# A change to a kernel

A Trainium2 kernel in raw Bass. Each change is traced through the code before it is run; then its result is given, and at the end why.

## The inputs

From the reference program:

~~~python
D_MODEL = 1024
BATCH = 1
SEQ = 256
DEPTH = 1
N_MEM = 256
ROPE_THETA = 10000.0
EPS = 1e-6
MAX_POS_OFFSET = 4096
NEG = -1e30
FORCE = 1e9
GLA_HEADS = 4
GLA_DK = D_MODEL // 2 // GLA_HEADS
GLA_DV = D_MODEL // GLA_HEADS
GLA_RANK = 16
GLA_TAU = 16.0
GLA_CHUNK = 64
NSA_HEADS = 16
NSA_KV_HEADS = 4
NSA_GROUP = NSA_HEADS // NSA_KV_HEADS
NSA_HD = D_MODEL // NSA_HEADS
CMP_LEN = 32
CMP_STRIDE = 16
CMP_HIDDEN = 256
SLC_BLOCK = 64
SLC_TOPN = 16
WINDOW = 512
NSA_Q_BLOCK = 64
N_NSA_BRANCH = 3
MEM_HEADS = 4
MEM_HD = D_MODEL // MEM_HEADS
N_BRANCH = 3
BRANCH_WIDTH = D_MODEL
SPLITS = (
    GLA_HEADS * GLA_DK,
    GLA_HEADS * GLA_DK,
    GLA_HEADS * GLA_DV,
    GLA_RANK,
    GLA_HEADS * GLA_DV,
    NSA_HEADS * NSA_HD,
    6 * NSA_KV_HEADS * NSA_HD,
    NSA_HEADS * N_NSA_BRANCH,
    NSA_HEADS * NSA_HD,
    MEM_HEADS * MEM_HD,
    MEM_HEADS * MEM_HD,
    N_BRANCH * D_MODEL,
)
D_IN = sum(SPLITS)
kernel_name = "hybrid_gla_nsa_memory_gated_block"
~~~

The reference program's inputs, by name, type and shape:

~~~text
x: float32 [1, 256, 1024]
mem: float32 [1, 256, 1024]
positions: int32 [1, 256]
norm_gain: float32 [1, 1024]
mem_norm_gain: float32 [1, 1024]
w_in: float32 [1, 1024, 11840]
w_gla_alpha: float32 [1, 16, 512]
b_gla_alpha: float32 [1, 512]
gla_out_norm: float32 [1, 256]
nsa_q_norm: float32 [1, 64]
nsa_k_norm: float32 [1, 3, 64]
pe_cmp_k: float32 [1, 32, 64]
pe_cmp_v: float32 [1, 32, 64]
w_cmp_k1: float32 [1, 32, 64, 256]
w_cmp_k2: float32 [1, 256, 64]
w_cmp_v1: float32 [1, 32, 64, 256]
w_cmp_v2: float32 [1, 256, 64]
w_mem_kv: float32 [1, 1024, 2048]
mem_q_norm: float32 [1, 256]
mem_k_norm: float32 [1, 256]
w_branch: float32 [1, 3, 1024, 1024]
w_out: float32 [1, 1024, 1024]
~~~

## The kernel

This version passes the check below. Parts that the changes do not touch are left out, as marked.

~~~python
from contextlib import ExitStack
import numpy as np
import concourse.bass as bass
from concourse import mybir
P = 128
SEQ, D, MEM = 256, 1024, 256
NT = SEQ // P
KB = D // P
NCOL = 512
GH, DK, DV, RANK, TAU, CHUNK = 4, 128, 256, 16, 16.0, 64
NH, NKV, HD = 16, 4, 64
HALF = HD // 2
NCMP, CSTRIDE, CLEN, CHID = 15, 16, 32, 256
NP_ = 16
MH, MHD = 4, 256
EPS, NEG = 1e-6, -1e30
SPLITS = (GH * DK, GH * DK, GH * DV, RANK, GH * DV, NH * HD, 6 * NKV * HD, NH * 3, NH * HD, MH * MHD, MH * MHD, 3 * D)
COL = [sum(SPLITS[:i]) for i in range(len(SPLITS))]
# ... lines 19 to 25 left out
MAGIC = 1.5 * 2.0 ** 23
F32, F32R, BF16 = mybir.dt.float32, mybir.dt.float32r, mybir.dt.bfloat16
U8, I32 = mybir.dt.uint8, mybir.dt.int32
ALU = mybir.AluOpType
ACT = mybir.ActivationFunctionType
AX = mybir.AxisListType.X
# ... lines 32 to 39 stand in the diff
PIECES["cmp0"] = PIECES["cmp1"] = 2
TICK_OF = {}
TICKS = []
for _j in JOBS:
    TICK_OF[_j] = len(TICKS)
    TICKS += [(_j, s) for s in range(PIECES[_j])]
NTICK = len(TICKS)
GEMMS = [j for j in JOBS]
# ... lines 48 to 65 stand in the diff
            at("act", T + t, "kv_square", b, t)
            at("dve", T + t, "kv_rope", b, t)
            at("act", T + t, "kv_rstd", b, t)
            at("pool", T + t, "kv_finish", b, t)
            at("pe", T + t + 1, "k_turn", b, t)
            at("act", T + t + 1, "k_turned", b, t)
    for t in range(NT):
# ... lines 73 to 79 stand in the diff
            at("act", T, "q_square", i, t)
            at("dve", T, "q_rope", i, t)
            at("pool", T, "q_finish", i, t)
            at("pe", T + t + 1, "q_turn", i, t)
            at("act", T + t + 1, "q_turned", i, t)
    at("act", end["nq1"] + 2, "q_rstd")
    T = end["small"]
    at("act", T, "small_out")
    at("dve", T, "gates")
    for kind in range(2):
        T = end[f"cmp{kind}"]
        at("act", T, "cmp_gelu", kind)
        at("pe", T + 1, "cmp_turn", kind)
        at("dve", T + 1, "cmp_turned", kind)
    T = end["cmp1"] + 1
    at("pe", T + 1, "kc")
    at("dve", T + 1, "kc_out")
    at("pool", T + 1, "vc_spread")
    at("pe", T + 2, "vc")
    at("dve", T + 2, "vc_out")
    for t in range(NT):
        at("pe", T + 2 + t, "cs", t)
        at("dve", T + 2 + t, "cs_max", t)
        at("act", T + 2 + t, "cs_exp", t)
# ... lines 104 to 121 stand in the diff
        at("pe", T + n + 2, "p_turn", *key)
# ... lines 123 to 129 stand in the diff
    for job in ("gq0", "gk0"):
        at("act", end[job], "gqk_out", job)
    for i in range(2):
        for t in range(NT):
# ... lines 134 to 140 stand in the diff
        at("dve", T + 1 + z, "z_min", z)
    at("act", T + 3, "z_log")
    at("dve", T + 3, "cumsum")
    T = max(nsa_end, end["gg1"]) + 1
    at("act", T, "chunk_exp_q")
    at("dve", T, "chunk_k")
# ... lines 147 to 149 left out
    T = T + 2
    for n, lv in enumerate(levels):
        L = T + 2 * n
        if lv not in ("diag", "chunk"):
            at("dve", L - 2, "level_diff", lv)
            if lv != "tiles":
                at("act", L - 2, "level_exp", lv)
                at("dve", L - 1, "level_k", lv)
                at("pool", L - 1, "level_q", lv)
# ... lines 159 to 161 left out
    T = T + 2 * len(levels)
# ... lines 163 to 165 left out
        at("dve", T + n, "go_out", n // 2, n % 2)
    gla_end = T + 4
    for i in range(2):
        for t in range(NT):
            at("act", end[f"ng{i}"], "silu", f"ng{i}", t)
            at("dve", end[f"ng{i}"], "nsa_gate", i, t)
# ... lines 172 to 178 stand in the diff
                at("act", end[f"mg{c}{i}"], "merge", c, i, t)
                at("dve", end[f"z{c}{i}"] + t // 2, "mix", c, i, t)
                if c != "b":
                    at("pool" if c != "m" else "dve", end[f"z{c}{i}"] + t // 2, "mix_add", c, i, t)
    T = end["mg1"] + 4
    for t in range(NT):
# ... lines 185 to 188 left out
    T = end["za1"] - 2
# ... lines 190 to 207 left out
    T = end["mv1"]
    for n in range(4):
        key = (n % 2, n // 2)
        at("pe", T + n, "ms", *key)
        at("dve", T + n, "ms_max", *key)
        at("act", T + n, "ms_exp", *key)
        at("pe", T + n + 1, "mp_turn", *key)
        at("dve", T + n + 1, "mp_turned", *key)
        at("pe", T + n + 2, "mo", *key)
        at("dve", T + n + 2, "mo_out", *key)
# ... lines 218 to 225 left out
    return {e: [sorted(tick, key=lambda item: URGENCY.get((e, item[0]), 0)) for tick in ticks]
            for e, ticks in plan.items()}
PLAN = make_plan()
def keys_of(engine, step):
    return [key for tick in PLAN[engine] for s, key in tick if s == step]
class Signal:
    def __init__(self, sem, keys, per=1):
        self.sem, self.per = sem, per
        self.place = {k: n for n, k in enumerate(keys)}
    def of(self, *key, part=None):
        return self.place[key] * self.per + (self.per if part is None else part + 1)
# ... lines 237 to 246 left out
RING_STEPS = ("vec_turn", "xt_turn", "k_turn", "vc_turn", "q_turn", "cmp_turn", "kc", "vc", "cs",
              "cs_turn", "s", "p_turn", "z", "level", "go", "y_turn", "mt_turn", "mq_sum",
              "mk_sum", "ms", "mp_turn", "mo")
def ring_plan():
    uses = [("vec_turn", ())] + [("xt_turn", (g,)) for g in range(4)]
    uses += [(s, k) for tick in PLAN["pe"] for s, k in tick if s in RING_STEPS]
    bank = {use: RING_BANKS[n % len(RING_BANKS)] for n, use in enumerate(uses)}
    before = {use: uses[n - len(RING_BANKS)] if n >= len(RING_BANKS) else None for n, use in enumerate(uses)}
    return bank, before
def layer(nc, x, mem, positions, norm_gain, mem_norm_gain, w_in, w_gla_alpha, b_gla_alpha, gla_out_norm,
# ... lines 257 to 260 left out
    with ctx:
        def sb(name, shape, dt=F32):
            return ctx.enter_context(nc.sbuf_tensor(name, shape, dt))
        def sem(name):
            return ctx.enter_context(nc.semaphore(name))
        raw = sb("raw", [P, RAW_SLOTS, 4, NCOL])
        whi = sb("whi", [P, SPLIT_SLOTS, 2 * NCOL], F32R)
        wlo = sb("wlo", [P, SPLIT_SLOTS, 2 * NCOL], F32R)
# ... lines 269 to 353 left out
        rsq = sb("rsq", [P, NT, NH])
# ... lines 355 to 370 left out
        msum = sb("msum", [P, NT, MH])
        ps = ctx.enter_context(nc.psum_tensor("ps", [P, 8, 512], F32))
        x_in = [sem(f"x_in{t}") for t in range(NT)]
        vec_in, small_in, mem_in = sem("vec_in"), sem("small_in"), sem("mem_in")
        raw_in = [sem(f"raw_in{i}") for i in range(RAW_SLOTS)]
        small_w = sem("small_w")
# ... lines 377 to 387 stand in the diff
        out_units = [k[:3] for tick in PLAN["pe"] for s, k in tick if s == "o" or (s == "pv" and k[3] == 0)]
        k_turn_done = Signal(sem("k_turn_done"), keys_of("pe", "k_turn"))
        vc_turn_done = Signal(sem("vc_turn_done"), keys_of("pe", "vc_turn"))
        q_turn_done = Signal(sem("q_turn_done"), keys_of("pe", "q_turn"))
        cmp_turn_done = Signal(sem("cmp_turn_done"), keys_of("pe", "cmp_turn"))
        kc_done = Signal(sem("kc_done"), keys_of("pe", "kc"))
# ... lines 394 to 410 left out
        kv_square_done = Signal(sem("kv_square_done"), keys_of("act", "kv_square"))
        kv_rstd_done = Signal(sem("kv_rstd_done"), keys_of("act", "kv_rstd"))
        k_turned_done = Signal(sem("k_turned_done"), keys_of("act", "k_turned"))
        vc_turned_done = Signal(sem("vc_turned_done"), keys_of("act", "vc_turned"))
        q_square_done = Signal(sem("q_square_done"), keys_of("act", "q_square"))
        q_turned_done = Signal(sem("q_turned_done"), keys_of("act", "q_turned"))
        q_rstd_done = Signal(sem("q_rstd_done"), keys_of("act", "q_rstd"))
        small_out_done = Signal(sem("small_out_done"), keys_of("act", "small_out"))
        cmp_gelu_done = Signal(sem("cmp_gelu_done"), keys_of("act", "cmp_gelu"))
        cs_exp_done = Signal(sem("cs_exp_done"), keys_of("act", "cs_exp"))
        s_exp_done = Signal(sem("s_exp_done"), keys_of("act", "s_exp"))
# ... lines 422 to 439 left out
        kv_rope_done = Signal(sem("kv_rope_done"), keys_of("dve", "kv_rope"))
        q_rope_done = Signal(sem("q_rope_done"), keys_of("dve", "q_rope"))
        gates_done = Signal(sem("gates_done"), keys_of("dve", "gates"))
        cmp_turned_done = Signal(sem("cmp_turned_done"), keys_of("dve", "cmp_turned"))
        kc_out_done = Signal(sem("kc_out_done"), keys_of("dve", "kc_out"))
        vc_out_done = Signal(sem("vc_out_done"), keys_of("dve", "vc_out"))
        cs_max_done = Signal(sem("cs_max_done"), keys_of("dve", "cs_max"))
        cs_sum_done = Signal(sem("cs_sum_done"), keys_of("dve", "cs_sum"))
        cs_turned_done = Signal(sem("cs_turned_done"), keys_of("dve", "cs_turned"))
        s_max_done = Signal(sem("s_max_done"), keys_of("dve", "s_max"))
        p_turned_done = Signal(sem("p_turned_done"), keys_of("dve", "p_turned"))
        o_out_done = Signal(sem("o_out_done"), keys_of("dve", "o_out"))
# ... lines 452 to 473 left out
        kv_finish_done = Signal(sem("kv_finish_done"), keys_of("pool", "kv_finish"))
        q_finish_done = Signal(sem("q_finish_done"), keys_of("pool", "q_finish"))
        cmp_blocks_done = Signal(sem("cmp_blocks_done"), keys_of("pool", "cmp_blocks"), per=4)
        vc_spread_done = Signal(sem("vc_spread_done"), keys_of("pool", "vc_spread"), per=4)
        gla_gain_done = Signal(sem("gla_gain_done"), keys_of("pool", "gla_gain"))
        level_q_done = Signal(sem("level_q_done"), keys_of("pool", "level_q"))
# ... lines 480 to 484 left out
        kv_sum_done = Signal(sem("kv_sum_done"), keys_of("dve", "kv_rope"))
        q_sum_done = Signal(sem("q_sum_done"), keys_of("dve", "q_rope"))
        x_norm_done = Signal(sem("x_norm_done"), [(0,), (1,)])
        xt_lo_done = Signal(sem("xt_lo_done"), [(g,) for g in range(4)])
# ... lines 489 to 491 left out
        mix_add_pool = Signal(sem("mix_add_pool"), keys_of("pool", "mix_add"))
        mix_add_dve = Signal(sem("mix_add_dve"), keys_of("dve", "mix_add"))
        ring_readers = {
            "vec_turn": vec_turned_done,
            "xt_turn": xt_lo_done,
            "k_turn": k_turned_done,
# ... lines 498 to 517 left out
        def ring(name, *key):
            return ps[:, ring_bank[(name, key)], :]
        def ring_reader(name, *key):
            return ring_readers[ring_before[(name, key)][0]].sem
        def ring_read(name, *key):
            before, its_key = ring_before[(name, key)]
            return ring_readers[before].of(*its_key)
        def job_end(job):
            return piece_done.of(TICK_OF[job] + PIECES[job] - 1)
        def job_bank(job, t):
            return ps[:, (JOBS.index(job) % 2) * 2 + t, :]
        def job_readers(job):
# ... lines 530 to 533 left out
            if job == "small":
# ... lines 535 to 537 left out
            if job in ("gq0", "gk0"):
# ... lines 539 to 541 left out
            if job[:2] in ("gg", "ng") or job in ("mg0", "mg1"):
# ... lines 543 to 555 left out
        for j in JOBS:
            if j == "small":
                loads.append((j, 0, 1))
# ... lines 559 to 562 left out
        load_of = {TICK_OF[j] + s0 + d: n for n, (j, s0, k) in enumerate(loads) for d in range(k)}
        def raw_piece(tick):
            job, s = TICKS[tick]
            slot = load_of[tick] % RAW_SLOTS
            if job == "small":
                return raw[:, slot, 0:2, :].rearrange("p k n -> p (k n)")[:, 0:KB * SMALL]
            return raw[:, slot, 2 * (s % 2):2 * (s % 2) + 2, :].rearrange("p k n -> p (k n)")
        def split_width(tick):
            return KB * SMALL if TICKS[tick][0] == "small" else 2 * NCOL
# ... lines 572 to 577 left out
        def _(sp):
            for t in range(NT):
                sp.dma_start(xtok[:, t, :], x[0, t * P:(t + 1) * P, :]).then_inc(x_in[t], 16)
            def weights(n):
                job, s0, k = loads[n]
                slot = n % RAW_SLOTS
                if n >= RAW_SLOTS:
                    j0, p0, k0 = loads[n - RAW_SLOTS]
                    for tick in range(TICK_OF[j0] + p0, TICK_OF[j0] + p0 + k0):
                        if is_split(tick):
                            m = order_of[tick]
                            sp.wait_ge(hi_made.sem, hi_made.of(m))
                            sp.wait_ge(lo_made(m).sem, lo_made(m).of(m))
                        else:
                            sp.wait_ge(piece_done.sem, piece_done.of(tick))
                if job == "small":
# ... lines 594 to 613 left out
                else:
                    c0 = {"kv": C_NKV, "nq": C_NQ, "gq": C_GQ, "gk": C_GK, "gv": C_GV, "gg": C_GG, "ng": C_NGATE,
# ... lines 616 to 635 left out
            for kind, w in enumerate((w_cmp_k2, w_cmp_v2)):
                for c in range(2):
                    sp.dma_start(w2[:, kind, :, c, :], w[0].rearrange("(b f) d -> f b d", f=P)).then_inc(small_in, 16)
            for n in range(1, len(loads)):
                if loads[n][0] == "za0" and loads[n][1] == 0:
# ... lines 641 to 655 left out
        def _(pe):
            def turn(bank, sources):
                for n, src in enumerate(sources):
# ... lines 659 to 661 left out
            def piece(tick):
                job, s = TICKS[tick]
                first, last = s == 0, s == PIECES[job] - 1
                if first and JOBS.index(job) >= 2:
                    for reader, key in job_readers(JOBS[JOBS.index(job) - 2]):
                        pe.wait_ge(reader.sem, reader.of(*key))
                if job.startswith("cmp"):
                    kind = int(job[3])
                    pe.wait_ge(raw_sem(tick), raw_value(tick))
                    if first:
                        pe.wait_ge(cmp_blocks_done.sem, cmp_blocks_done.of(kind))
                    w = raw[:, load_of[tick] % RAW_SLOTS, :, :].rearrange("p a n -> p (a n)")
                    for c in range(8):
                        ins = pe.matmul(job_bank(job, 0)[0:60, 0:CHID], blocks[:, kind, 8 * s + c, :],
                                        w[:, c * CHID:(c + 1) * CHID], start=(first and c == 0),
                                        stop=(last and c == 7))
                    ins.then_inc(piece_done.sem, 1)
                    return
                n = order_of[tick]
                pe.wait_ge(hi_made.sem, hi_made.of(n))
                pe.wait_ge(lo_made(n).sem, lo_made(n).of(n))
                slot = n % SPLIT_SLOTS
                kn, width = (KB, SMALL) if job == "small" else (2, NCOL)
                hi = whi[:, slot, 0:kn * width].rearrange("p (k n) -> p k n", k=kn)
                lo = wlo[:, slot, 0:kn * width].rearrange("p (k n) -> p k n", k=kn)
                if job[0] == "z" or job[:2] in ("mk", "mv"):
# ... lines 688 to 699 stand in the diff
                for d in range(kn):
                    k = 2 * s + d if job != "small" else d
                    start, stop = k == 0, k == KB - 1
                    if job in CHAN:
                        for m in range(4):
                            o = job_bank(job, m // 2)[:, (m % 2) * SEQ:(m % 2 + 1) * SEQ]
# ... lines 706 to 711 left out
                    elif job == "small":
# ... lines 713 to 732 left out
                ins.then_inc(piece_done.sem, 1)
            def k_turn(b, t):
                pe.wait_ge(kv_finish_done.sem, kv_finish_done.of(b, t))
                pe.wait_ge(ring_reader("k_turn", b, t), ring_read("k_turn", b, t))
                turn(ring("k_turn", b, t), [kdup[:,
# ... lines 738 to 748 left out
            def cmp_turn(kind):
                pe.wait_ge(cmp_gelu_done.sem, cmp_gelu_done.of(kind))
                pe.wait_ge(ring_reader("cmp_turn", kind), ring_read("cmp_turn", kind))
                turn(ring("cmp_turn", kind), [hid[:, kind,
# ... lines 753 to 786 left out
            def out_free(b, t, u):
                n = out_units.index((b, t, u))
# ... lines 789 to 796 left out
            def s(b, t, u, q):
# ... lines 798 to 805 left out
                for i, h8 in enumerate(unit_heads(t, q)):
# ... lines 807 to 820 left out
            def pv(b, t, u, q):
# ... lines 822 to 826 left out
                for i, h8 in enumerate(unit_heads(t, q)):
# ... lines 828 to 842 left out
            def level(lv, t):
                if lv == "diag":
                    k, q = kg, qg
                    pe.wait_ge(gqk_out_done.sem, gqk_out_done.of("gk0"))
# ... lines 847 to 943 left out
            steps = {f.__name__: f for f in (k_turn, vc_turn, q_turn, cmp_turn, kc, vc, cs, cs_turn, o, s, p_turn, pv,
# ... lines 945 to 955 left out
            for tick in range(len(PLAN["pe"])):
                if tick < NTICK:
                    piece(tick)
                for name, key in PLAN["pe"][tick]:
                    steps[name](*key)
        def job_pair(job):
            b0 = (JOBS.index(job) % 2) * 2
            return ps[:, b0:b0 + 2, :]
        @block.scalar
        def _(act):
            act_links = Count()
            loaded = [None]
            def f(out_, in_, func, **kw):
                if TABLE_SET.get(func, loaded[0]) != loaded[0]:
                    loaded[0] = TABLE_SET[func]
                    act.preload_act_table_set(loaded[0])
                return act.activation(out_, in_, func, **kw)
            def hi_half(tick):
                n = order_of[tick]
                act.wait_ge(raw_sem(tick), raw_value(tick))
# ... lines 976 to 982 stand in the diff
                act.wait_ge(act_chain, act_links.next())
                return f(out_, out_, ACT.Exp, scale=-0.5, **({"bias": bias} if bias is not None else {}))
            def kv_square(b, t):
                act.wait_ge(piece_done.sem, job_end(f"kv{b}"))
                if (b, t) != (0, 0):
                    act.wait_ge(kv_sum_done.sem, kv_sum_done.of(*((b, 0) if t else (b - 1, 1))))
# ... lines 989 to 997 left out
            def kv_rstd(b, t):
                act.wait_ge(kv_sum_done.sem, kv_sum_done.of(b, t))
                rsqrt(rsk[:, b, t, :], ssk[:, b, t, :], HD).then_inc(kv_rstd_done.sem, 1)
            def k_turned(b, t):
                act.wait_ge(k_turn_done.sem, k_turn_done.of(b, t))
                dst = ct[:, 0] if b == 0 else kt[:, b - 1]
                act.copy(dst[:, :, t * P:(t + 1) * P], ring("k_turn", b, t).rearrange("p (g s) -> p g s",
                        g=NKV)).then_inc(k_turned_done.sem, 1)
            def vc_turned(t):
# ... lines 1007 to 1009 left out
            def q_square(i, t):
                act.wait_ge(piece_done.sem, job_end(f"nq{i}"))
# ... lines 1012 to 1016 left out
            def q_turned(i, t):
# ... lines 1018 to 1020 left out
            def q_rstd():
                act.wait_ge(q_sum_done.sem, q_sum_done.of(1, 1))
                rsqrt(rsq[:, :, :], ssq[:, :, :], HD, bias=ln_scale[:, 0:1]).then_inc(q_rstd_done.sem, 1)
            def small_out():
                act.wait_ge(piece_done.sem, job_end("small"))
                act.copy(lrt[:, :], job_bank("small", 0)[0:RANK, 0:SEQ])
                g = job_bank("small", 1)[:, 0:128].rearrange("p (t n) -> p t n", t=NT)[:, :, 0:NH * 3]
                f(gates[:, :, :], g, ACT.Exp, scale=-1.0).then_inc(small_out_done.sem, 1)
            def cmp_gelu(kind):
                act.wait_ge(piece_done.sem, job_end(f"cmp{kind}"))
                f(hid[:, kind, :], job_bank(f"cmp{kind}", 0)[0:60, 0:CHID],
                        ACT.Gelu_apprx_tanh).then_inc(cmp_gelu_done.sem, 1)
            def cs_exp(t):
                act.wait_ge(cs_max_done.sem, cs_max_done.of(t))
                f(csc[:, t, :, :], csc[:, t, :, :], ACT.Exp).then_inc(cs_exp_done.sem, 1)
            def s_exp(b, t, u, q):
# ... lines 1037 to 1044 left out
                for i, h8 in enumerate(unit_heads(t, q)):
# ... lines 1046 to 1050 left out
            def gqk_out(job):
                act.wait_ge(piece_done.sem, job_end(job))
                dst = (qg if job == "gq0" else kg).rearrange("p h s -> p (h s)")
                src = job_pair(job).rearrange("p b n -> p (b n)")
                act.mul(dst, src, DK ** -0.5 if job == "gq0" else 1.0).then_inc(gqk_out_done.sem, 1)
            def silu(job, t):
                act.wait_ge(piece_done.sem, job_end(job))
                i = int(job[2])
                cols = slice(i * NCOL, (i + 1) * NCOL)
                if job[0] == "g":
                    act.wait_ge(piece_done.sem, piece_done.of(TICK_OF["cmp1"] + 1))
# ... lines 1062 to 1110 left out
            def y_hi(c, i, t):
                act.wait_ge(y_turn_done.sem, y_turn_done.of(c, i, t))
                last_user = {"b": None, "a": "zb1", "m": "mv1", "out": "mgm1"}[c]
                if last_user:
                    act.wait_ge(piece_done.sem,
# ... lines 1116 to 1118 left out
            def merge(c, i, t):
                act.wait_ge(piece_done.sem, job_end(f"mg{c}{i}"))
# ... lines 1121 to 1135 left out
            def mt_hi(g):
                act.wait_ge(mt_turn_done.sem, mt_turn_done.of(g))
                act.wait_ge(piece_done.sem, job_end("za1"))
# ... lines 1139 to 1142 left out
            def mq_square(i):
                act.wait_ge(piece_done.sem, job_end(f"mq{i}"))
# ... lines 1145 to 1152 left out
            def mk_square(i):
                act.wait_ge(piece_done.sem, job_end(f"mk{i}"))
# ... lines 1155 to 1161 left out
            def ms_exp(t, hp):
# ... lines 1163 to 1165 left out
                if n >= 2:
                    act.wait_ge(mp_turn_done.sem, n - 1)
                for i in range(2):
                    h = 2 * hp + i
                    ins = f(mprobs[:, n % 2, i * MEM:(i + 1) * MEM], ring("ms", t, hp)[:, i * MEM:(i + 1) * MEM],
                            ACT.Exp, bias=nbias[:, n % 4, i:i + 1], scale=rsmq[:, h, t:t + 1],
# ... lines 1172 to 1178 stand in the diff
            act.preload_act_table_set(loaded[0])
            act.wait_ge(consts, 2)
            for t in range(NT):
                act.wait_ge(x_in[t], 16)
                f(oa[:, t, :], xtok[:, t, :], ACT.Square, accum_out=ssx[:, t:t + 1]).then_inc(act_chain, 1)
                act.wait_ge(act_chain, act_links.next())
            rsqrt(rsx[:, 0:2], ssx[:, 0:2], D).then_inc(x_rstd_done.sem, 1)
            hi_half(0)
            act.wait_ge(vec_turned_done.sem, vec_turned_done.of())
            for g in range(4):
                act.wait_ge(xt_turn_done.sem, xt_turn_done.of(g))
                for k in range(2):
# ... lines 1191 to 1197 stand in the diff
            f(ang[:, 2], ang[:, 3], ACT.Abs).then_inc(act_chain, 1)
# ... lines 1199 to 1206 stand in the diff
        def _(dve):
            dve_links = Count()
            tt, ts, stt = dve.tensor_tensor, dve.tensor_scalar, dve.scalar_tensor_tensor
            def lo_half(tick):
# ... lines 1211 to 1217 stand in the diff
            def halves(bank, n, v, t):
                w = n * HD
                x = bank[:, 0:w].rearrange("p (h a d) -> p h a d", h=n, a=2)
                ra = rope_a[:, 0:w].rearrange("p (h a d) -> p h a d", h=n, a=2)
                rb = rope_b[:, 0:w].rearrange("p (h a d) -> p h a d", h=n, a=2)
                tt(ra, x, rope_c[:, v, t, :, :].unsqueeze(1).broadcast_to([P, n, 2, HALF]), ALU.mult)
# ... lines 1224 to 1227 left out
            def kv_rope(b, t):
# ... lines 1229 to 1236 left out
            def q_rope(i, t):
# ... lines 1238 to 1250 left out
            def cmp_turned(kind):
                dve.wait_ge(cmp_turn_done.sem, cmp_turn_done.of(kind))
                src = ring("cmp_turn", kind)[:, 0:256].rearrange("p (f n) -> p f n", f=2)[:, :, 0:60]
                dve.tensor_copy(hid_t[:, kind, :, :], src).then_inc(cmp_turned_done.sem, 1)
            def kc_out():
# ... lines 1256 to 1261 left out
            def vc_out():
# ... lines 1263 to 1267 left out
            def cs_max(t):
                dve.wait_ge(cs_done.sem, cs_done.of(t))
                dve.wait_ge(q_rstd_done.sem, q_rstd_done.of())
# ... lines 1271 to 1278 left out
            def cs_sum(t):
# ... lines 1280 to 1283 left out
                       ALU.mult).then_inc(cs_sum_done.sem, 1)
            def cs_turned(t):
                dve.wait_ge(cs_turn_done.sem, cs_turn_done.of(t))
                dve.tensor_copy(cpt[:, t, :, :], ring("cs_turn", t)[:, 0:256].rearrange("p (u q) -> p u q",
                        u=2)).then_inc(cs_turned_done.sem, 1)
            def s_max(b, t, u, q):
# ... lines 1290 to 1295 stand in the diff
                                       AX, ALU.max).then_inc(dve_chain, 1)
                dve.wait_ge(dve_chain, dve_links.next())
                h = unit_heads(t, q)
                hs = slice(8 * u + h[0], 8 * u + h[-1] + 1, 2)
                stt(nbias[:, n % 4, 0:nh], smax[:, n % 4, 0:nh], -1.0, rsq[:, t, hs], ALU.mult,
                        ALU.mult).then_inc(s_max_done.sem, 1)
            def p_turned(b, t, u, q):
# ... lines 1303 to 1307 left out
            def o_out(b, t, u):
# ... lines 1309 to 1315 left out
                    sums = ssum[:, b, t, hs]
                dve.reciprocal(oweight[:, :], sums).then_inc(dve_chain, 1)
                dve.wait_ge(dve_chain, dve_links.next())
                g = gates[:, t, :].rearrange("p (h b) -> p h b", b=3)[:, hs, b]
                tt(oweight[:, :], oweight[:, :], g, ALU.mult).then_inc(dve_chain, 1)
                dve.wait_ge(dve_chain, dve_links.next())
# ... lines 1322 to 1328 stand in the diff
                    dve.wait_ge(dve_chain, dve_links.next())
                    tt(dst, dst, oprod, ALU.add).then_inc(o_out_done.sem, 1)
            def gv_out(i, t):
                dve.wait_ge(piece_done.sem, job_end(f"gv{i}"))
                dve.tensor_copy(vg[:, t, i * NCOL:(i + 1) * NCOL], job_bank(f"gv{i}", t)).then_inc(gv_out_done.sem, 1)
            def z_min(i):
# ... lines 1335 to 1359 left out
            def chunk_mult():
# ... lines 1361 to 1365 left out
                dve.wait_ge(gqk_out_done.sem, gqk_out_done.of("gk0"))
# ... lines 1367 to 1429 left out
            def nsa_gate(i, t):
                dve.wait_ge(silu_done.sem, silu_done.of(f"ng{i}", t))
# ... lines 1432 to 1439 left out
            def mix(c, i, t):
                dve.wait_ge(merge_done.sem, merge_done.of(c, i, t))
                dve.wait_ge(piece_done.sem, job_end(f"z{c}{i}"))
# ... lines 1443 to 1454 left out
            def mix_add(c, i, t):
# ... lines 1456 to 1487 left out
            def mv_out(i, t):
                dve.wait_ge(piece_done.sem, job_end(f"mv{i}"))
                dve.wait_ge(go_done.sem, go_done.of(1, 1))
                dve.tensor_copy(mv[:, t, i * NCOL:(i + 1) * NCOL], job_bank(f"mv{i}", t)).then_inc(mv_out_done.sem, 1)
            def ms_max(t, hp):
                n = ms_max_done.place[(t, hp)]
                dve.wait_ge(ms_done.sem, ms_done.of(t, hp))
                if n == 0:
                    dve.wait_ge(s_exp_done.sem, s_exp_done.of(*keys_of("act", "s_exp")[-1]))
# ... lines 1497 to 1513 left out
                    y = ob[:, t, (2 * hp + i) * MHD:(2 * hp + i + 1) * MHD]
                    ins = stt(y, ring("mo", t, hp)[:, i * MHD:(i + 1) * MHD], oweight[:, i:i + 1], y, ALU.mult,
                              ALU.mult)
                ins.then_inc(mo_out_done.sem, 1)
            def final(i, t):
                dve.wait_ge(piece_done.sem, job_end(f"out{i}"))
# ... lines 1520 to 1526 stand in the diff
            dve.wait_ge(vec_turn_done.sem, vec_turn_done.of())
            dve.tensor_copy(vect[:, :], ring("vec_turn")[:, 0:56]).then_inc(dve_chain, 1)
            dve.wait_ge(dve_chain, dve_links.next())
            tt(mqk_gain[:, :], vect[:, 20:22], vect[:, 22:24], ALU.mult).then_inc(vec_turned_done.sem, 1)
# ... lines 1531 to 1536 stand in the diff
                    ins = stt(xtl[:, 2 * g + k, :], ring("xt_turn", g)[:, k * SEQ:(k + 1) * SEQ],
# ... lines 1538 to 1544 stand in the diff
            dve.wait_ge(dve_chain, dve_links.next())
            dve.tensor_copy(ang[:, 2, :, 0:1], ang[:, 3, :, 0:1]).then_inc(dve_chain, 1)
            dve.wait_ge(dve_chain, dve_links.next())
            for t in range(NT):
                ts(ang[:, 0, t, :], inv[:, :], ang[:, 2, t, 0:1], None, ALU.mult).then_inc(dve_chain, 1)
                dve.wait_ge(dve_chain, dve_links.next())
            ts(ang[:, 1], ang[:, 0], 1.0 / TWO_PI, MAGIC, ALU.mult, ALU.add).then_inc(dve_chain, 1)
            dve.wait_ge(dve_chain, dve_links.next())
            ts(ang[:, 1], ang[:, 1], MAGIC, None, ALU.subtract).then_inc(dve_chain, 1)
            dve.wait_ge(dve_chain, dve_links.next())
            stt(ang[:, 2], ang[:, 1], -C1, ang[:, 0], ALU.mult, ALU.add).then_inc(dve_chain, 1)
            dve.wait_ge(dve_chain, dve_links.next())
# ... lines 1557 to 1565 stand in the diff
        def _(pool):
            pool_links = Count()
            tt = pool.tensor_tensor
            def lo_half(tick):
# ... lines 1570 to 1576 stand in the diff
                pool.wait_ge(lo_made_pool.sem, lo_made_pool.of(order_of[tick]))
            def kv_finish(b, t):
                pool.wait_ge(kv_rope_done.sem, kv_rope_done.of(b, t))
                tt(rope_a[:, 0:256], rope_a[:, 0:256], rope_b[:, 0:256], ALU.add).then_inc(pool_chain, 1)
                pool.wait_ge(pool_chain, pool_links.next())
                pool.wait_ge(kv_rstd_done.sem, kv_rstd_done.of(b, t))
# ... lines 1583 to 1589 left out
            def q_finish(i, t):
# ... lines 1591 to 1593 left out
            def cmp_blocks(kind):
                if kind == 0:
# ... lines 1596 to 1598 left out
                for l in range(2):
                    d = slice(l * HD, (l + 1) * HD)
                    tokens = ct[d, kind].rearrange("p g (b o) -> p g b o", o=CSTRIDE)
                    for c1 in range(2):
                        src = tokens[:, :, c1:c1 + NCMP, l::2]
                        pe_ = vect[d, 24 + 16 * kind + 8 * c1:32 + 16 * kind + 8 * c1]
                        pe_ = pe_.unsqueeze(1).unsqueeze(1).broadcast_to([HD, NKV, NCMP, 8])
                        dst = blocks[d, kind, 8 * c1:8 * c1 + 8, :].rearrange("p c (g n) -> p g n c", g=NKV)
                        ins = tt(dst, src, pe_, ALU.add)
                        ins.then_inc(cmp_blocks_done.sem, 1)
                        pool.wait_ge(cmp_blocks_done.sem, cmp_blocks_done.of(kind, part=2 * l + c1))
            def vc_spread():
# ... lines 1611 to 1618 left out
            def gla_gain(i, t):
# ... lines 1620 to 1624 left out
            def level_q(lv):
                pool.wait_ge(level_exp_done.sem, level_exp_done.of(lv))
                pool.wait_ge(gqk_out_done.sem, gqk_out_done.of("gk0"))
# ... lines 1628 to 1637 left out
            def mix_add(c, i, t):
# ... lines 1639 to 1642 left out
            def level_mask(lv):
# ... lines 1644 to 1653 left out
                pool.wait_ge(pool_chain, pool_links.next())
                select(v, [[-2 * half, nb], [0, 2]] + inner, 0, 1, 0.0).then_inc(pool_chain, 1)
                pool.wait_ge(pool_chain, pool_links.next())
                select(v, [[2 * half, nb], [0, 2]] + inner, half - 1, -1, 0.0).then_inc(pool_chain, 1)
                pool.wait_ge(pool_chain, pool_links.next())
                select(v, [[0, nb], [1, 2]] + inner, -1, 0, 0.0).then_inc(pool_chain, 1)
# ... lines 1660 to 1666 stand in the diff
            def part(ins, n):
                ins.then_inc(consts, 1)
                pool.wait_ge(consts, n)
            pool.memset(ident[:, :], 0.0).then_inc(pool_chain, 1)
            pool.wait_ge(pool_chain, pool_links.next())
            part(select(ident[:, :], [[-1, P]], 0, 1, 1.0, ALU.not_equal), 1)
# ... lines 1673 to 1707 left out
                    tt(rope_c[:, v, :, a, :], cosines, g[:, a:a + 1, :].broadcast_to([P, NT, HALF]),
                            ALU.mult).then_inc(pool_chain, 1)
                    pool.wait_ge(pool_chain, pool_links.next())
                    tt(rope_s[:, v, :, a, :], sines, g[:, 1 - a:2 - a, :].broadcast_to([P, NT, HALF]),
                            ALU.mult).then_inc(pool_chain, 1)
                    pool.wait_ge(pool_chain, pool_links.next())
# ... lines 1714 to 1723 stand in the diff
        "w_mem_kv", "mem_q_norm", "mem_k_norm", "w_branch", "w_out"]
def kernel(**inputs):
    import concourse.bacc as bacc
    from concourse.bass_utils import run_bass_kernel_spmd
    nc = bacc.Bacc("TRN2", target_bir_lowering=False, num_devices=1)
    arrays = {name: np.ascontiguousarray(inputs[name]) for name in _INS}
    arrays["rope_inv"] = np.float32(10000.0) ** (-np.arange(HALF, dtype=np.float32) / np.float32(HALF))
    feed, args = {}, []
    for name, a in arrays.items():
        feed[f"in_{name}"] = a
        args.append(nc.dram_tensor(f"in_{name}", a.shape, mybir.dt.from_np(a.dtype), kind="ExternalInput").ap())
    args.append(nc.dram_tensor("out_0", (1, SEQ, D), F32, kind="ExternalOutput").ap())
# ... lines 1736 to 1738 left out
~~~

## The check

Each version is built for the chip and then run in the instruction-level simulator with its race detector on. The run must end, and the outputs must be finite and agree with the reference within bounds. A version can fail by a data race, a semaphore race, a deadlock, NaN or inf, wrong values, a read of memory that it has not written, or a refusal by the build. The simulator fills memory that was never written with NaN and refuses most reads of bytes that still belong to an earlier tile.

## Change 1, to the kernel above

~~~diff
--- before.py
+++ after.py
@@ -32,8 +32,8 @@
 TABLE_SET = {ACT.Exp: "natural_log_exp_and_others", ACT.Ln: "natural_log_exp_and_others",
              ACT.Silu: "silu_and_others", ACT.Sin: "silu_and_others", ACT.Sigmoid: "sigmoid_and_others",
              ACT.Gelu_apprx_tanh: "gelu_apprx_tanh_and_others"}
-JOBS = ["kv0", "kv1", "kv2", "nq0", "nq1", "small", "cmp0", "cmp1", "gq0", "gk0", "gv0", "gv1", "gg0", "gg1",
-        "mgb0", "mgb1", "ng0", "ng1", "zb0", "zb1", "mga0", "mga1", "mg0", "mg1", "za0", "za1", "mq0", "mq1",
+JOBS = ["kv0", "kv1", "kv2", "nq0", "nq1", "small", "cmp0", "cmp1", "gq0", "gk0", "gg0", "gg1", "gv0", "gv1",
+        "ng0", "ng1", "mgb0", "mgb1", "zb0", "zb1", "mga0", "mga1", "mg0", "mg1", "za0", "za1", "mq0", "mq1",
         "mk0", "mk1", "mv0", "mv1", "mgm0", "mgm1", "zm0", "zm1", "out0", "out1"]
 PIECES = {j: 4 for j in JOBS}
 PIECES["small"] = 1
@@ -48,18 +48,25 @@
 CHAN = ("gq0", "gk0", "mq0", "mq1", "mk0", "mk1")
 BRANCH = {"a": 0, "b": 1, "m": 2}
 RAW_SLOTS, SPLIT_SLOTS, AHEAD = 3, 4, 2
+POOL_FROM = 6
 POOL_EVERY = 3
 def is_split(tick):
     return not TICKS[tick][0].startswith("cmp")
 def lo_on_pool(n):
-    return n % POOL_EVERY == 1 and n > 2 * POOL_EVERY
+    return n % POOL_EVERY == 1 and n > POOL_FROM
 LATER = {}
 URGENCY = {}
+SPLITS = [tick for tick in range(NTICK) if is_split(tick)]
 def make_plan():
     plan = {e: [[] for _ in range(NTICK + 12)] for e in ("pe", "act", "dve", "pool")}
     def at(engine, tick, step, *key):
-        plan[engine][tick + LATER.get((engine, step), 0)].append((step, key))
+        later = LATER.get((engine, step), 0) + (LATER.get((engine, step, key[0]), 0) if key else 0)
+        plan[engine][max(tick + later, 0)].append((step, key))
     end = {j: TICK_OF[j] + PIECES[j] for j in JOBS}
+    for tick in range(SPLIT_SLOTS, NTICK):
+        if is_split(tick):
+            at("act", tick - AHEAD, "hi_half", tick)
+            at("pool" if lo_on_pool(SPLITS.index(tick)) else "dve", tick - AHEAD, "lo_half", tick)
     for b in range(3):
         T = end[f"kv{b}"]
         for t in range(NT):
@@ -73,7 +80,7 @@
         at("pe", end["kv0"] + 2 + t, "vc_turn", t)
         at("act", end["kv0"] + 2 + t, "vc_turned", t)
     for kind in range(2):
-        at("pool", end["kv0"] + 4 + kind, "cmp_blocks", kind)
+        at("pool", end["kv2"] + 1 + 3 * kind, "cmp_blocks", kind)
     for i in range(2):
         T = end[f"nq{i}"]
         for t in range(NT):
@@ -104,18 +111,20 @@
         at("dve", T + 3 + t, "cs_sum", t)
         at("pe", T + 4 + t, "cs_turn", t)
         at("dve", T + 4 + t, "cs_turned", t)
-        for u in range(2):
-            at("pe", T + 5 + t * 2 + u, "o", 0, t, u)
-            at("dve", T + 5 + t * 2 + u, "o_out", 0, t, u)
-    T = T + 6
+    T = end["nq1"] + 3
     order = []
-    for b in (1, 2):
+    for b in (1, 0, 2):
         for t in range(NT):
             for u in range(2):
-                for s in range(2 if t == 0 else 4):
+                for s in range(1 if b == 0 else 2 if t == 0 else 4):
                     order.append((b, t, u, s))
     for n, key in enumerate(order):
         b, t, u, s = key
+        if b == 0:
+            at("pe", T + n + 3, "o", b, t, u)
+            at("dve", T + n + 3, "o_out", b, t, u)
+            z_start = T + n + 4
+            continue
         at("pe", T + n, "s", *key)
         at("dve", T + n, "s_max", *key)
         at("act", T + n, "s_exp", *key)
@@ -123,7 +132,7 @@
         at("dve", T + n + 2, "p_turned", *key)
         at("pe", T + n + 3, "pv", *key)
         if s == (1 if t == 0 else 3):
-            at("dve", T + n + 4, "o_out", b, t, u)
+            at("dve", T + n + 3, "o_out", b, t, u)
     nsa_end = T + len(order) + 4
     for lv in range(7):
         at("pool", end["gq0"] + 2 * lv, "level_mask", lv)
@@ -134,7 +143,7 @@
             at("dve", end[f"gv{i}"] + t, "gv_out", i, t)
             at("act", end[f"gg{i}"] + t // 2, "silu", f"gg{i}", t)
             at("pool", end[f"gg{i}"] + 1 + t, "gla_gain", i, t)
-    T = end["gg0"]
+    T = max(z_start, end["gg0"])
     for z in range(2):
         at("pe", T + 1 + z, "z", z)
         at("act", T + 1 + z, "z_abs", z)
@@ -172,7 +181,7 @@
     for c in ("b", "a", "m"):
         for i in range(2):
             for t in range(NT):
-                T = {"b": end[f"ng{i}"] + t, "a": gla_end + 1 + 2 * i + t, "m": end["mv1"] + 5 + 2 * i + t}[c]
+                T = {"b": end[f"ng{i}"] + 1 + t, "a": gla_end + 1 + 2 * i + t, "m": end["mv1"] + 5 + 2 * i + t}[c]
                 at("pe", T, "y_turn", c, i, t)
                 at("act", T, "y_hi", c, i, t)
                 at("dve", T, "y_lo", c, i, t)
@@ -377,11 +386,10 @@
         out_written = sem("out_written")
         consts = sem("consts")
         act_chain, dve_chain, pool_chain = sem("act_chain"), sem("dve_chain"), sem("pool_chain")
-        splits = [n for n in range(NTICK) if is_split(n)]
-        order_of = {tick: n for n, tick in enumerate(splits)}
-        hi_made = Signal(sem("hi_made"), [(n,) for n in range(len(splits))])
-        lo_made_dve = Signal(sem("lo_made_dve"), [(n,) for n in range(len(splits)) if not lo_on_pool(n)])
-        lo_made_pool = Signal(sem("lo_made_pool"), [(n,) for n in range(len(splits)) if lo_on_pool(n)])
+        order_of = {tick: n for n, tick in enumerate(SPLITS)}
+        hi_made = Signal(sem("hi_made"), [(n,) for n in range(len(SPLITS))])
+        lo_made_dve = Signal(sem("lo_made_dve"), [(n,) for n in range(len(SPLITS)) if not lo_on_pool(n)])
+        lo_made_pool = Signal(sem("lo_made_pool"), [(n,) for n in range(len(SPLITS)) if lo_on_pool(n)])
         piece_done = Signal(sem("piece_done"), [(n,) for n in range(NTICK)])
         def lo_made(n):
             return lo_made_pool if lo_on_pool(n) else lo_made_dve
@@ -688,12 +696,12 @@
                     ah, al = yth, ytl
                 else:
                     ah, al = xth, xtl
+                if job == "kv0":
+                    pe.wait_ge(xt_lo_done.sem, xt_lo_done.of(s))
                 if s == 0:
                     if job == "mk0":
                         for g in range(4):
                             pe.wait_ge(mt_lo_done.sem, mt_lo_done.of(g))
-                    if job == "kv0":
-                        pe.wait_ge(xt_lo_done.sem, xt_lo_done.of(3))
                 if (job[0] == "z" or job == "out0") and s % 2 == 0:
                     for t in range(NT):
                         pe.wait_ge(y_lo_done.sem, y_lo_done.of(job[1] if job[0] == "z" else "out", s // 2, t))
@@ -976,7 +984,7 @@
                 if TICKS[tick][0] == "small":
                     act.wait_ge(small_w, 16)
                 if n >= SPLIT_SLOTS:
-                    act.wait_ge(piece_done.sem, piece_done.of(splits[n - SPLIT_SLOTS]))
+                    act.wait_ge(piece_done.sem, piece_done.of(SPLITS[n - SPLIT_SLOTS]))
                 act.copy(whi[:, n % SPLIT_SLOTS, 0:split_width(tick)], raw_piece(tick)).then_inc(hi_made.sem, 1)
             def rsqrt(out_, in_, width, bias=None):
                 f(out_, in_, ACT.Ln, bias=eps[:, :], scale=1.0 / width).then_inc(act_chain, 1)
@@ -1172,7 +1180,7 @@
                             accum_out=msum[:, t, h:h + 1])
                 ins.then_inc(ms_exp_done.sem, 1)
             steps = {g.__name__: g for g in (
-                kv_square, kv_rstd, k_turned, vc_turned, q_square, q_turned, q_rstd, small_out, cmp_gelu, cs_exp,
+                hi_half, kv_square, kv_rstd, k_turned, vc_turned, q_square, q_turned, q_rstd, small_out, cmp_gelu, cs_exp,
                 s_exp, gqk_out, silu, z_abs, z_log, chunk_exp_q, chunk_exp_k, level_exp, go_rstd, y_hi, merge,
                 mem_square, mem_rstd, mt_hi, mq_square, mq_rstd, mk_square, mk_rstd, ms_exp)}
             loaded[0] = TABLE_SET[ACT.Exp]
@@ -1191,7 +1199,7 @@
                     ins = f(xth[:, 2 * g + k, :], ring("xt_turn", g)[:, k * SEQ:(k + 1) * SEQ], ACT.Copy,
                             scale=gain[:, 2 * g + k:2 * g + k + 1])
                 ins.then_inc(xt_hi_done.sem, 1)
-            for tick in range(1, AHEAD):
+            for tick in range(1, SPLIT_SLOTS):
                 hi_half(tick)
             act.wait_ge(angles_done.sem, angles_done.of())
             f(sines, ang[:, 3], ACT.Sin)
@@ -1199,8 +1207,6 @@
             act.wait_ge(act_chain, act_links.next())
             f(cosines, ang[:, 2], ACT.Sin, scale=-1.0, bias=half_pi[:, :]).then_inc(sincos_done.sem, 1)
             for tick in range(len(PLAN["act"])):
-                if tick + AHEAD < NTICK and is_split(tick + AHEAD):
-                    hi_half(tick + AHEAD)
                 for name, key in PLAN["act"][tick]:
                     steps[name](*key)
         @block.vector
@@ -1211,7 +1217,7 @@
                 n = order_of[tick]
                 dve.wait_ge(hi_made.sem, hi_made.of(n))
                 if n >= SPLIT_SLOTS:
-                    dve.wait_ge(piece_done.sem, piece_done.of(splits[n - SPLIT_SLOTS]))
+                    dve.wait_ge(piece_done.sem, piece_done.of(SPLITS[n - SPLIT_SLOTS]))
                 w, slot = split_width(tick), n % SPLIT_SLOTS
                 dve.tensor_tensor(wlo[:, slot, 0:w], raw_piece(tick), whi[:, slot, 0:w].bitcast(F32),
                                   ALU.subtract).then_inc(lo_made_dve.sem, 1)
@@ -1290,6 +1296,8 @@
                 nh, nk = (4, P) if t == 0 else (2, 2 * P)
                 n = s_max_done.place[(b, t, u, q)]
                 dve.wait_ge(s_done.sem, s_done.of(b, t, u, q))
+                if n == 0:
+                    dve.wait_ge(q_rstd_done.sem, q_rstd_done.of())
                 if n >= 4:
                     dve.wait_ge(s_exp_done.sem, n - 3)
                 dve.tensor_reduce(smax[:, n % 4, 0:nh], ring("s", b, t, u, q).rearrange("p (h k) -> p h k", h=nh),
@@ -1322,7 +1330,7 @@
                 w = oweight[:, :].unsqueeze(2).broadcast_to([P, 8, HD])
                 src = ps[:, OUT_BANK, :].rearrange("p (h d) -> p h d", h=8)
                 dst = ob[:, t, u * NCOL:(u + 1) * NCOL]
-                if b == 0:
+                if b == 1:
                     tt(dst.rearrange("p (h d) -> p h d", h=8), src, w, ALU.mult).then_inc(o_out_done.sem, 1)
                 else:
                     tt(oprod.rearrange("p (h d) -> p h d", h=8), src, w, ALU.mult).then_inc(dve_chain, 1)
@@ -1520,7 +1528,7 @@
                 y = xtok[:, t, i * NCOL:(i + 1) * NCOL]
                 tt(y, job_bank(f"out{i}", t), y, ALU.add).then_inc(final_done.sem, 1)
             steps = {g.__name__: g for g in (
-                kv_rope, q_rope, cmp_turned, kc_out, vc_out, cs_max, cs_sum, cs_turned, s_max, p_turned, o_out,
+                lo_half, kv_rope, q_rope, cmp_turned, kc_out, vc_out, cs_max, cs_sum, cs_turned, s_max, p_turned, o_out,
                 gv_out, z_min, cumsum, chunk_k, chunk_mult, level_diff, level_k, level_take, go_out, nsa_gate, y_lo,
                 mix, mix_add, mem_norm, mt_lo, mq_out, mk_out, mk_norm, mv_out, ms_max, mp_turned, mo_out, final)}
             steps["gates"] = gates_
@@ -1531,6 +1539,7 @@
             dve.wait_ge(x_rstd_done.sem, x_rstd_done.of())
             for t in range(NT):
                 ts(ob[:, t, :], xtok[:, t, :], rsx[:, t:t + 1], None, ALU.mult).then_inc(x_norm_done.sem, 1)
+            lo_half(0)
             for g in range(4):
                 dve.wait_ge(xt_hi_done.sem, xt_hi_done.of(g))
                 for k in range(2):
@@ -1538,7 +1547,6 @@
                               gain[:, 2 * g + k:2 * g + k + 1], xth[:, 2 * g + k, :].bitcast(F32), ALU.mult,
                               ALU.subtract)
                 ins.then_inc(xt_lo_done.sem, 1)
-            lo_half(0)
             lo_half(1)
             dve.wait_ge(small_in, 16 * 10)
             dve.tensor_copy(ang[:, 3, :, 0:1], pos_i[:, :].unsqueeze(2)).then_inc(dve_chain, 1)
@@ -1557,9 +1565,9 @@
             stt(ang[:, 0], ang[:, 1], -C2, ang[:, 2], ALU.mult, ALU.add).then_inc(dve_chain, 1)
             dve.wait_ge(dve_chain, dve_links.next())
             stt(ang[:, 3], ang[:, 1], -C3, ang[:, 0], ALU.mult, ALU.add).then_inc(angles_done.sem, 1)
+            lo_half(2)
+            lo_half(3)
             for tick in range(len(PLAN["dve"])):
-                if tick + AHEAD < NTICK and is_split(tick + AHEAD) and not lo_on_pool(order_of[tick + AHEAD]):
-                    lo_half(tick + AHEAD)
                 for name, key in PLAN["dve"][tick]:
                     steps[name](*key)
         @block.gpsimd
@@ -1570,7 +1578,7 @@
                 n = order_of[tick]
                 pool.wait_ge(hi_made.sem, hi_made.of(n))
                 if n >= SPLIT_SLOTS:
-                    pool.wait_ge(piece_done.sem, piece_done.of(splits[n - SPLIT_SLOTS]))
+                    pool.wait_ge(piece_done.sem, piece_done.of(SPLITS[n - SPLIT_SLOTS]))
                 w, slot = split_width(tick), n % SPLIT_SLOTS
                 pool.tensor_tensor(wlo[:, slot, 0:w], raw_piece(tick), whi[:, slot, 0:w].bitcast(F32),
                                   ALU.subtract).then_inc(lo_made_pool.sem, 1)
@@ -1660,7 +1668,7 @@
                 pool.wait_ge(pool_chain, pool_links.next())
                 pool.tensor_copy(lmask[:, lv, :], lmask_f[:, :]).then_inc(pool_chain, 1)
                 pool.wait_ge(pool_chain, pool_links.next())
-            steps = {g.__name__: g for g in (level_mask, kv_finish, q_finish, cmp_blocks, vc_spread, gla_gain, level_q, mix_add)}
+            steps = {g.__name__: g for g in (lo_half, level_mask, kv_finish, q_finish, cmp_blocks, vc_spread, gla_gain, level_q, mix_add)}
             def select(tile, pattern, base, mult, fill, op=ALU.is_ge):
                 return pool.affine_select(out=tile, in_=tile, pattern=pattern, compare_op=op, fill=fill, base=base,
                                           channel_multiplier=mult)
@@ -1714,10 +1722,8 @@
             pool.tensor_scalar(rope_s[:, :, :, 0, :], rope_s[:, :, :, 0, :], -1.0, None,
                     ALU.mult).then_inc(rope_tables_done.sem, 1)
             pool.wait_ge(rope_tables_done.sem, rope_tables_done.of())
-            for tick in range(-AHEAD, len(PLAN["pool"])):
-                if tick + AHEAD < NTICK and is_split(tick + AHEAD) and lo_on_pool(order_of[tick + AHEAD]):
-                    lo_half(tick + AHEAD)
-                for name, key in PLAN["pool"][tick] if tick >= 0 else []:
+            for tick in range(len(PLAN["pool"])):
+                for name, key in PLAN["pool"][tick]:
                     steps[name](*key)
 _INS = ["x", "mem", "positions", "norm_gain", "mem_norm_gain", "w_in", "w_gla_alpha", "b_gla_alpha", "gla_out_norm",
         "nsa_q_norm", "nsa_k_norm", "pe_cmp_k", "pe_cmp_v", "w_cmp_k1", "w_cmp_k2", "w_cmp_v1", "w_cmp_v2",
~~~

### Trace

**Step 1. Hunks in order.**
- `JOBS`: `gg0, gg1` go before `gv0, gv1`, and `ng0, ng1` before `mgb0, mgb1`. This alters tick numbers and load order.
- `POOL_FROM = 6`, module-level `SPLITS` (rebinding the column tuple), a keyed `LATER` and a clamp in `at`; `hi_half`/`lo_half` become plan entries.
- `cmp_blocks` moves to `end["kv2"] + 1 + 3*kind`.
- Attention starts at `end["nq1"] + 3` in branch order 1, 0, 2; `o` joins that loop; `o_out` is one tick earlier; `z_start` is new.
- `z` starts at `max(z_start, end["gg0"])`; `y_turn` of "b" is one tick later.
- `order_of` and the `*_made` signals are built from `SPLITS`.
- `kv0` waits for `xt_lo_done.of(s)` per piece.
- ACT and DVE prologues split four pieces; step tables gain the half functions; loops lose the inline calls.
- `s_max` gains a `q_rstd_done` wait; `o_out` overwrites for `b == 1`; `lo_half(0)` precedes the `xtl` loop.

**Step 2. Does rebinding `SPLITS` corrupt column offsets?** `COL = [sum(SPLITS[:i]) ...]` runs earlier, on the tuple. Printed later uses want ticks: `SPLITS[n - SPLIT_SLOTS]`, `SPLITS.index(tick)`. `NTICK` and `is_split` are defined before the new assignment. No printed line reads widths from it afterwards.

**Step 3. Is every half made once, in signal order?** ACT makes 0, then 1, 2, 3 from `range(1, SPLIT_SLOTS)`, then piece 4 at tick 2. DVE makes 0, 1, 2, 3, then 4, 5, 6, 8, 9. `n % 3 == 1 and n > 6` gives Pool 7, 10, 13, the old set. Piece 4 waits for `piece_done` of 0, piece 10 for 6 at tick 8. `small` is tick 20 (n=20); cmp occupies 21 to 24; tick 25 is n=21 and waits for tick 17. The last piece is made at `NTICK - 3`, inside the plan. In each tick a half is inserted before the other steps, and `URGENCY = {}` leaves the sort stable.

**Step 4. Can the prologue lock?** `hi_half(3)` waits only for raw data, since n is below 4. The first `RAW_SLOTS` loads do not wait for slot release. DVE signals `angles_done` before `lo_half(2)`; ACT's `hi_half(2)` and `(3)` precede its wait on `angles_done`. `lo_half(0)` needs `hi_made` 0, which ACT issues before waiting for `xt_turn`. No cycle.

**Step 5. Is the weaker `kv0` wait enough?** Piece s reads `k = 2*s + d`, chunks 2s and 2s+1. Group g writes `xtl[:, 2*g + k]` and increments on the second chunk; in-order DVE covers the first. Each `xt_lo` waits on `xt_hi_done.of(g)`, so `xth` is covered. `s == 3` has waited for all groups before `kv1`.

**Step 6. Job banks.** New indices: gg0 10, gg1 11, gv0 12, gv1 13, ng0 14, ng1 15, mgb0 16, mgb1 17. First ticks are 33, 37, 41, 45, 49, 53, 57, 61. gv0 at 41 waits for gg0's reader at ACT 37; ng0 at 49 for `gv_out` at 45 and 46; ng1 at 53 for 49 and 50; mgb0 at 57 for `silu` at 53; zb0 at 65 for `merge` at 61. Readers precede writers. `job_readers` works from job names; its full body is left out, and the printed conditions match `gg` and `ng`.

**Step 7. Attention schedule.** T=23. Branch 1 is n=0..11, branch 0 n=12..15, branch 2 n=16..27. `s` runs at 23..34 and 39..50; `o` at 38..41; the last `pv` is at 53. `cs_turned` is at 30 and 31, so `o` follows it. Is there a lock at tick 27? PE order is kc, pv(1), p_turn(2), s(4). DVE order is kc_out, o_out(1,0,0), p_turned(2), s_max(4). pv(1) needs p_turned(1) at DVE 26, p_turn(2) needs s_exp(2) at ACT 25. The orders agree. At tick 28, PE has vc, cs(0), p_turn(3), s(5) and DVE answers vc_out, cs_max(0), p_turned(3), s_max(5); again consistent.

**Step 8. Ring and output-bank reuse.** `ring_plan` derives use order from the plan, so interleaving `cs` and `s` changes bank and predecessor together. Each consumer sits in its producer's tick or earlier than the reuse. `out_units` also follows the plan: eight... corrected: branch 1 has four units, then four `o`, then four of branch 2. The o_out of (1,1,1) is at 37 and `o` at 38; o_out(0,1,1) at 41 and pv(2,0,0,0) at 42. The body of `out_free` is left out.

**Step 9. Does `s_max` read `rsq` too soon?** Formerly `cs_max` waited for `q_rstd_done` first on DVE. Now s_max(0) at 23 precedes cs_max at 28. The added `if n == 0: dve.wait_ge(q_rstd_done.sem, ...)` closes this; q_rstd is at ACT 22.

**Step 10. Is `ob` initialised and ordered?** Branch 1 writes `dst`; 0 and 2 add through `oprod`. Every (t, u) gets branch 1 first. `ob` earlier held normalised x, read by `xt_turn`; PE executed those long before any pv. `gates` is written at DVE 21, and o_out first reads it at 27. Even with no explicit wait, s_max(0) increments `dve_chain` after it and waits; the Trainium skill's vector page calls for a semaphore on same-engine read-after-write, and its PSUM page calls that queue strict FIFO.

**Step 11. Compressed blocks and slots.** cmp_blocks run at Pool 13 and 16; PE needs them at 21 and 23. Raw load 15 (gq0) reuses load 12, cmp tick 22, and `hi_half(25)` is at ACT 23. Load 17 follows tick 24 and is wanted at ACT 27. No circular wait.

**Step 12. GLA and gates.** z runs at 43 and 44, after the last `o` at 41. nsa_end is 55 and GLA starts at 56; gv_out ends at 50. nsa_gate(0) at DVE 53 is inserted after o_out(2,1,1), also at 53. y_turn "b" begins at PE 54, after the last pv, so `y_hi` with `last_user` None still follows every attention read by PE. "a" starts at 77 if `levels`, which is not printed, has seven entries, and waits for zb1, tick 72.

**Step 13. What stays open: aliasing.** `silu` of gg moves from tick 45 to 37, now ahead of `o`; `silu` of ng moves to 53, beside the final pv; and probabilities are written while cmp work continues. Buffer views and several waits are left out. The printed `act.wait_ge(piece_done.sem, piece_done.of(TICK_OF["cmp1"] + 1))` guards a gg overlap with cmp data. No printed line shows another overlap.

**Step 14. Weighing.** No printed fault survives. The riskiest new access is the early `rsq` read in `s_max`, closed by its new wait. The residual risk is a race through an unseen shared buffer. The forecast is that the version will pass.

Verdict before the run: it passes the check (chance of passing: 70 in 100).

### Result

The version passed the check.

## Why change 1 passed

A near version failed with a data race:

~~~text
RaceCondition: Single-core race (core 0)
READ(rsq) without proper synchronization with prior op WRITE(rsq) which is Activation instruction #80, but this READ is only synchronized with Activation instructions through #78.
Prior Instruction I-4007 : ACT Activation wait:S[act_chain]>=11 out=[dt.float32@rsq_set:[[32, 128], [1, 32]]] in=[dt.float32@rsq_set:[[32, 128], [1, 32]], dt.float32@ln_scale_set:[[2, 128], [1, 1]], -0.5, 0] func=ActivationFunctionType.Exp  update:S[q_rstd_done]++1
[cut]
~~~

From that version to this one (the hunks that bear on the fault; 8 others are left out):

~~~diff
--- before.py
+++ after.py
@@ -1296,4 +1297,6 @@
                 n = s_max_done.place[(b, t, u, q)]
                 dve.wait_ge(s_done.sem, s_done.of(b, t, u, q))
+                if n == 0:
+                    dve.wait_ge(q_rstd_done.sem, q_rstd_done.of())
                 if n >= 4:
                     dve.wait_ge(s_exp_done.sem, n - 3)
~~~

The easiest break is the early read of `rsq`. Attention now starts at `T = end["nq1"] + 3`, tick 23, while `cs_max`, which waits on `q_rstd_done`, stays at tick 28. Before the change attention began at tick 32, so that wait in `cs_max` came earlier on DVE and protected `s_max`'s `stt(nbias..., rsq[:, t, hs], ...)`.

`q_rstd` is at ACT 22, yet an earlier tick in the plan orders nothing across engines. Waiting on `s_done` does not show that the final `Exp` into `rsq` is done. The new line does:

`if n == 0: dve.wait_ge(q_rstd_done.sem, q_rstd_done.of())`

DVE runs its steps in order, so this one wait serves every later `s_max`.

The near version lacks that line. Its message names a READ of `rsq` synchronised through Activation #78, against the WRITE by #80, I-4007, which updates `q_rstd_done`. The reader's instruction is cut; `s_max` is the likely one. The 8 other hunks are not printed; the message names only `rsq`. The deciding rule is the message's, with the code showing what is waited on; the Trainium skill's overview agrees that engines synchronise only through semaphores. Without the wait a chip could likely read unfinished `rsq` (not run).

The trace in hindsight. The forecast was right, and Step 9 decided it: `s_max(0)` at 23, `cs_max` at 28, `q_rstd` at ACT 22, closed by the added wait. Step 7's list for tick 28, "PE has vc, cs(0), p_turn(3), s(5)", omits pv(2), which falls there as 23 + 2 + 3; the orders still agree.

Step 12's "starts at 77" needs the length of `levels`, which is not printed; it has nine entries, so "a" starts at 81. Step 11's load numbers rest on the left-out construction of `loads`, Step 6 on `job_readers`, and Step 8 on `out_free`. Step 13 left aliasing open; the pass settles it for the simulator's race detector on this version only. No second fault was named.

To carry over. When a schedule change moves a consumer ahead of the step whose wait used to cover a shared operand, check that the consumer is still ordered behind that operand's producer, by its own wait or by an earlier wait that covers it; a plan tick before it is not an ordering between engines.
